# A change to a kernel

A Trainium2 kernel in Tile. Each change is traced through the code before it is run; then its result is given, and at the end why.

## The inputs

From the reference program:

~~~python
D_MODEL = 1024
BATCH = 1
SEQ = 512
DEPTH = 1
N_META = 16
ATT_HEADS = 4
ATT_HEAD_DIM = 64
ATT_V_DIM = 2 * ATT_HEAD_DIM
REC_HEADS = 4
REC_DK = 128
REC_DV = 128
ATT_WIDTH = ATT_HEADS * ATT_V_DIM
REC_WIDTH = REC_HEADS * REC_DV
MIX_WIDTH = ATT_WIDTH + REC_WIDTH
COL_SIZES = (
    ATT_HEADS * 2 * ATT_HEAD_DIM,
    ATT_HEADS * 2 * ATT_HEAD_DIM,
    ATT_WIDTH,
    REC_HEADS * REC_DK,
    REC_HEADS * REC_DK,
    REC_WIDTH,
    REC_WIDTH,
)
IN_COLS = sum(COL_SIZES)
SPLIT_POINTS = tuple(int(v) for v in np.cumsum(COL_SIZES)[:-1])
Q_BLOCK = 128
REC_CHUNK = 64
ROPE_THETA = 10000.0
PEER_HEADS = 8
PEER_QUERY_DIM = 256
N_KEYS = 128
N_EXPERTS = N_KEYS * N_KEYS
PEER_TOPK = 16
PEER_BLOCK = 128
EPS = 1e-6
DEPTH_2 = 4
N_MIXERS = 3
EXPAND = 2
D_INNER = EXPAND * D_MODEL
POOL_WINDOWS = (2, 4, 8, 16)
N_POOL_GROUPS = len(POOL_WINDOWS)
POOL_GROUP = D_INNER // N_POOL_GROUPS
CONV_WIDTH = 3
N_HEADS = 16
QK_NOPE_DIM = 128
QK_ROPE_DIM = 64
Q_LORA_RANK = 384
def setup_inputs(seed=0):
    out = dict(first_inputs(seed))
    for name, value in second_inputs(seed + 1).items():
        if name != "x":
            out[name + "_2"] = value
    return out
def setup_inputs(seed=0):
    import zlib
    import numpy as np
    out = dict(_drawn_inputs(seed))
    spreads = {}
    factors = {'diff_lambda_k2': 4.173,
     'pool_norm_2': 2.777,
     'pool_scale_2': 3.941,
     'conv_norm_2': 2.79,
     'mla_norm_2': 8.0,
     'mla_q_norm_2': 8.0,
     'mla_kv_norm_2': 8.0,
     'final_norm_2': 2.795}
    for name, (base, spread) in spreads.items():
        noise = np.random.default_rng([zlib.crc32(name.encode()), seed]).standard_normal(out[name].shape)
        drawn = base * np.exp(spread * noise) if base else spread * noise
        out[name] = __import__('jax').numpy.asarray(drawn.astype(out[name].dtype))
    for name, factor in factors.items():
        out[name] = (out[name] * factor).astype(out[name].dtype)
    return out
~~~

## The kernel

This version passes the check below. Parts that the changes do not touch are left out, as marked.

~~~python
import math
from contextlib import ExitStack
import numpy as np
import concourse.bass as bass
import concourse.tile as tile
from concourse import mybir
from concourse._compat import with_exitstack
F32 = mybir.dt.float32
F32R = mybir.dt.float32r
F16 = mybir.dt.float16
U32 = mybir.dt.uint32
U16 = mybir.dt.uint16
I32 = mybir.dt.int32
AF = mybir.ActivationFunctionType
OP = mybir.AluOpType
AX = mybir.AxisListType
PSUM = bass.MemoryType.PSUM
DRAM = bass.MemoryType.DRAM
NM = 16
S = 512
T = NM + S
D = 1024
KT = D // 128
H1 = 4
HD = 64
NH2 = 16
EPS = 1e-6
LAM_INIT = 0.8 - 0.6 * math.exp(-0.3 * 0)
ATT_SCALE2 = (128 + 64) ** -0.5
NEG = -1e30
GSCALE = 2.0 ** 14
MAGIC = 12582912.0
SHIFT = 18.0
# ... lines 34 to 45 stand in the diff
for _name, _w in (("cos", T), ("sin", T), ("perm", 128), ("causal", 128), ("lev", 8 * 128),
                  ("invcnt", 64), ("invf", 1)):
    _c[_name] = (_n, _w)
    _n += _w
CST_COLS = _n
_v = {}
_n = 0
for _name, _w in (("mix", 8), ("ffn", 8), ("fin", 8), ("pool0", 8), ("pool1", 8), ("conv", 8),
                  ("mla", 8), ("fin2", 8), ("ps0", 16), ("ps1", 16), ("cw", 48), ("qn", 3),
                  ("kvn", 2), ("lb", 8), ("recn", 4), ("subln", 1), ("lam", 4)):
# ... lines 56 to 67 stand in the diff
               stop=None):
    nc = tc.nc
    vector, scalar, gpsimd, tensor, sync = nc.vector, nc.scalar, nc.gpsimd, nc.tensor, nc.sync
    cp = ctx.enter_context(tc.tile_pool(name="cp", bufs=1))
    hp = ctx.enter_context(tc.tile_pool(name="hp", bufs=1))
    wp = ctx.enter_context(tc.tile_pool(name="wp", bufs=4))
    xp = ctx.enter_context(tc.tile_pool(name="xp", bufs=KT))
    np_ = ctx.enter_context(tc.tile_pool(name="np", bufs=1))
    pm = ctx.enter_context(tc.tile_pool(name="pm", bufs=8, space=PSUM))
    cs = cp.tile([128, CST_COLS - 2 * T - 8 * 128], F32, name="cs")
    vc = cp.tile([128, VEC_COLS], F32, name="vc")
    c0 = _c["perm"][0]
    def ccol(name):
        o, w = _c[name]
        if o > _c["lev"][0]:
            o -= 8 * 128
        return cs[:, o - c0:o - c0 + w]
    def vcol(name, i=0, n=1):
        o, w = _v[name]
        return vc[:, o + i:o + i + n]
    H = hp.tile([128, KT, T], F32, name="H")
    scalar.dma_start(vc, vec)
    l0 = _c["lev"][0]
    h = [H[:, kt, NM:] for kt in range(KT)]
    ident = cp.tile([128, 128], F32, name="ident")
    gpsimd.memset(ident, 1.0)
    gpsimd.affine_select(ident, ident, pattern=[[-1, 128]], base=0, channel_multiplier=1,
                         compare_op=OP.is_equal, fill=0.0)
# ... lines 96 to 99 left out
    mshift = cp.tile([128, 1], F32, name="mshift")
    gpsimd.memset(mshift, -SHIFT)
    def load_x():
        for kt in range(KT):
            sync.dma_start(H[:, kt], xT[kt])
# ... lines 105 to 107 left out
    def ptile():
        return pm.tile([128, 512], F32, name="mm")
    def load_w(src, n=1024, pool=None, bufs=None):
        pool = pool or wp
        raw = wp.tile([128, 1024], F32, name="wraw", bufs=3)
        sync.dma_start(raw[:, :n], src)
        hi = pool.tile([128, 1024], F32R, name="whi", bufs=bufs)
        scalar.copy(hi[:, :n], raw[:, :n])
        lo = pool.tile([128, 1024], F32R, name="wlo", bufs=bufs)
        vector.tensor_sub(lo[:, :n], raw[:, :n], hi[:, :n].bitcast(F32))
        return hi, lo
    def mm3(ps, sh, sl, mh, ml, start, stop):
        tensor.matmul(ps, sh, mh, start=start, stop=False)
        tensor.matmul(ps, sh, ml, start=False, stop=False)
        tensor.matmul(ps, sl, mh, start=False, stop=stop)
    def mm_steps(ps, w, off, x, stride=128):
        hi, lo = w
        us = 3 * x[0][0].shape[1] / 2400.0
        for k, (xh, xl) in enumerate(x):
            o = off + k * stride
            mm3(ps, hi[:, o:o + 128], lo[:, o:o + 128], xh, xl, k == 0, k == len(x) - 1)
            yield us
    def mm_tile(*args, **kw):
        for _ in mm_steps(*args, **kw):
            pass
    def rstd(ss, n, scale):
        p = ss.shape[0]
        t = np_.tile([128, 32], F32, name="rs_t", bufs=2)
        vector.tensor_scalar(t[:p, :n], ss, scale, EPS, op0=OP.mult, op1=OP.add)
        r = np_.tile([128, 32], F32, name="rs_r", bufs=3)
        gpsimd.tensor_tensor(r[:p, :n], t[:p, :n], mhalf[:p, :n], op=OP.pow)
        return r
    def bcast_cols(ps, r, c, n=4, off=0):
        for t in range(n):
            tensor.matmul(ps[:, off + t * 128:off + (t + 1) * 128],
                          r[:, c + t:c + t + 1].to_broadcast([128, 128]), ident, start=True, stop=True)
    def sumsq(tiles, scales=None, two=False):
        acc = None
        n = tiles[0].shape[1]
        for i, t in enumerate(tiles):
            sq = np_.tile([128, T], F32, name="sq", bufs=2)
            scalar.activation(sq[:, :n], t, AF.Square, scale=scales[:, i:i + 1] if scales is not None else 1.0)
            if two and i == len(tiles) - 1:
                return acc, sq
            if acc is None:
                acc = sq
            else:
                a2 = np_.tile([128, T], F32, name="acc", bufs=2)
                gpsimd.tensor_tensor(a2[:, :n], acc[:, :n], sq[:, :n], op=OP.add)
                acc = a2
        return acc
    def norm_r(acc, width):
        ss = ptile()
        parts = acc if isinstance(acc, tuple) else (acc,)
        for t in range(4):
            for p in parts:
                tensor.matmul(ss[:, t:t + 1], p[:, t * 128:(t + 1) * 128], ones[:, 0:1], start=p is parts[0],
                              stop=p is parts[-1])
        return rstd(ss[:, 0:4], 4, 1.0 / width)
    def spread(r):
        pb = ptile()
        bcast_cols(pb, r, 0)
        rb = np_.tile([128, T], F32, name="rb", bufs=2)
        scalar.copy(rb[:, :512], pb)
        return rb[:, :512]
    def split(x32, n=512, tagp="x", pool=None, bufs=None):
        pool = pool or xp
        hi = pool.tile([128, T if tagp == "x" else n], F32R, name=tagp + "h", bufs=bufs)
        lo = pool.tile([128, T if tagp == "x" else n], F32R, name=tagp + "l", bufs=bufs)
        scalar.copy(hi[:, :n], x32)
        vector.tensor_sub(lo[:, :n], x32, hi[:, :n].bitcast(F32))
        return hi[:, :n], lo[:, :n]
    def split_scaled(src, wc, n=512):
# ... lines 181 to 186 left out
        for dp in range(4):
# ... lines 188 to 193 left out
        for _ in out_steps(wsrc, parts):
            pass
    def puller(feed):
        turn = [0]
# ... lines 198 to 218 left out
    def token_mix():
        with tc.tile_pool(name="b1", bufs=1, reuse_waits="tile") as bp:
            def at(name="a"):
                return bp.tile([128, T], F32, name="a", bufs=20)
            pre = {16: load_w(w_in[16])}
# ... lines 224 to 226 left out
            acc = sumsq([H[:, kt] for kt in range(KT)])
# ... lines 228 to 267 left out
            rb = bp.tile([128, T], F32, name="rb1")
# ... lines 269 to 307 left out
            def proj_tok(i, v):
                ws = [load_w(w_tok[i, k2]) for k2 in range(4)]
# ... lines 310 to 321 left out
            def rec_mm(hd):
                pf = yield from proj_all(16 + hd)
                pq = yield from proj_real(12 + hd)
# ... lines 325 to 341 left out
            def rec_head(hd, kf, f, q):
# ... lines 343 to 345 left out
                tiles = [slice(NM + j * 128, NM + (j + 1) * 128) for j in range(4)]
# ... lines 347 to 357 left out
                while b < 512:
# ... lines 359 to 387 left out
                    tp = tv.rearrange("p (n two) -> p n two", two=2)
# ... lines 389 to 426 left out
            def att_proj(hd):
                kT, qT = at(), at()
# ... lines 429 to 432 left out
            def att_scores(kT, qT, i):
# ... lines 434 to 436 left out
                for p in range(2):
                    rows = slice(p * 64, (p + 1) * 64)
# ... lines 439 to 453 left out
                    scalar.activation(s[:, :nk], s[:, :nk], AF.Sigmoid, bias=cf[:, p:p + 1],
                                      scale=rq8[:, i:i + 1], accum_out=cf[:, 4 + p:5 + p])
# ... lines 456 to 460 left out
                vector.scalar_tensor_tensor(w[:, :nk], pr[0][:, :nk], cf[:, 6:7], pr[1][:, :nk],
                                            op0=OP.mult, op1=OP.add)
                return w
            def att_head(hd, kT, qT):
                po = None
                ws = {0: att_scores(kT, qT, 0)}
                yield
                for i in range(4):
                    nk = NM + (i + 1) * 128
                    if i < 3:
                        ws[i + 1] = att_scores(kT, qT, i + 1)
                        yield
                    w = ws.pop(i)
                    pt = ptile()
                    for j in range(i + 1):
                        tensor.transpose(pt[:, j * 128:(j + 1) * 128], w[:, NM + j * 128:NM + (j + 1) * 128], ident)
                    pt2 = ptile()
                    tensor.transpose(pt2[:NM, :128], w[:, :NM], ident)
                    wT = at()
                    scalar.copy(wT[:, :nk - NM], pt[:, :nk - NM])
                    wm = bp.tile([NM, 128], F32, name="wm", bufs=2)
                    scalar.copy(wm, pt2[:NM, :128])
                    yield
                    while 0 not in have:
                        yield
                    po = po or ptile()
                    vs = slice(hd * 128, (hd + 1) * 128)
                    qs = slice(i * 128, (i + 1) * 128)
# ... lines 489 to 492 left out
                yield from head_norm(hd, po, subw)
            heads = [None] * 8
            rgs = [None] * 4
            def head_norm(i, po, wc):
                o = at()
                scalar.copy(o[:, :512], po)
                sq = at()
                gpsimd.tensor_tensor(sq[:, :512], o[:, :512], o[:, :512], op=OP.mult)
                yield
                ss = ptile()
                for t in range(4):
                    tensor.matmul(ss[:, t:t + 1], sq[:, t * 128:(t + 1) * 128], ones[:, 0:1], start=True, stop=True)
# ... lines 505 to 511 left out
            def gate_proj(hd):
                sg = at()
                ps = yield from proj_real(24 + hd)
                silu_to(sg[:, :512], ps, rb[:, NM:])
                rgs[hd] = sg
            vr = bp.tile([128, 5, 512], F32, name="vt", bufs=2)
            va = bp.tile([128, 5, 512], F32, name="vt", bufs=2)
            live, ready, late, have = [], [], [], set()
            def base():
                def throttle():
                    while len(ready) > 1:
# ... lines 523 to 532 left out
                for hd in (2, 3):
                    yield from throttle()
                    p0 = yield from rec_mm(hd)
                    rec_start(hd, *p0)
                    yield from throttle()
                    yield from att_proj(hd - 1)
                yield from throttle()
                yield from att_proj(3)
                for hd in range(4):
                    yield from gate_proj(hd)
                while None in heads[4:]:
                    yield None
                parts = []
                for hd in range(4):
                    o = heads[4 + hd]
                    vector.tensor_tensor(o[:, :512], o[:, :512], rgs[hd][:, :512], op=OP.mult)
                    parts.append(split(o[:, :512]))
                yield from out_steps(w_out[1], parts)
            feed = [base()]
            pull = puller(feed)
            while feed or live or ready:
                while ready and len(live) < 3:
                    live.append(ready.pop(0))
                    pull(START)
                if not live:
                    pull(1.0)
                for g in list(live):
                    if next(g, live) is live:
                        live.remove(g)
                    pull(FILL1)
            accumulate_out(w_out[0], [split(o[:, :512]) for o in heads[:4]])
# ... lines 564 to 570 stand in the diff
                srcs += [u_t[e] for e in range(gr * 8, gr * 8 + 8) if e >= EARLY]
                srcs += [v_t[gr * 4 + q2, half] for half in range(2) for q2 in range(4)]
            ws = []
            def ahead():
                while srcs and len(ws) <= AHEAD:
                    ws.append(load_w(srcs.pop(0)))
            def next_w():
# ... lines 578 to 599 stand in the diff
        def list_scores(c, q):
            ps = ptile()
# ... lines 602 to 666 stand in the diff
                rep = bp.tile([128, 128], F32, name="rep", bufs=2)
                vector.max(tv[:, hd, 0:8], cand[:, hd])
                vector.max_index(tp[:, hd, 0:8], tv[:, hd, 0:8], cand[:, hd])
# ... lines 670 to 750 stand in the diff
            mm_tile(ps[:, :ND], next_w(), 0, xn)
            if e % 2 == 0:
                hid[0] = bp.tile([128, 2, ND], F32, name="hid", bufs=2)
# ... lines 754 to 857 stand in the diff
        parts = []
        for n, gr in enumerate(order):
            if gr * 8 >= EARLY:
                parts = []
                for q in range(8):
                    ps = ptile()
                    mm_tile(ps[:, :ND], next_w(), 0, xn)
                    a = np_.tile([128, T], F32, name="acc", bufs=2)
                    scalar.activation(a[:, :ND], ps[:, :ND], AF.Gelu)
                    parts += weighted([a[:, :ND]], g, q)
                    slot()
            coming = []
            nxt = order[n + 1] if n < 15 else None
            if n < 15:
                g = get_gates(nxt)
            for half in range(2):
                acc = [ptile() for _ in range(4)]
                for q2 in range(4):
                    if half and nxt is not None and nxt * 8 < EARLY:
                        hh = bp.tile([128, 2, ND], F32, name="hh", bufs=2)
                        sync.dma_start(hh, hid_d[nxt * 4 + q2])
                        w = next_w()
                        coming += weighted([hh[:, q] for q in range(2)], g, q2 * 2)
                    else:
                        w = next_w()
                    for q in range(2):
                        mh, ml = parts[q2 * 2 + q]
                        for dt in range(4):
                            sl = slice(q * 512 + dt * 128, q * 512 + (dt + 1) * 128)
                            mm3(acc[dt][:, :ND], w[0][:, sl], w[1][:, sl], mh, ml, q2 + q == 0, q2 * 2 + q == 7)
                    slot()
                for dt in range(4):
# ... lines 890 to 897 stand in the diff
        for kt in range(KT):
            vector.scalar_tensor_tensor(h[kt], h[kt], vcol("fin2", kt), rb, op0=OP.mult, op1=OP.mult)
    def pool_layer(L):
        with tc.tile_pool(name="pl", bufs=1, reuse_waits="tile") as bp:
            pre = [load_w(pw_in[L, c]) for c in range(2)]
            if L == 0:
                w12 = bp.tile([128, KT], F32, name="w12")
                vector.tensor_tensor(w12, vcol("fin", 0, KT), vcol("pool0", 0, KT), op=OP.mult)
            else:
                w12 = vcol("pool1", 0, KT)
            xw = [split_scaled(h[kt], w12[:, kt:kt + 1]) for kt in range(KT)]
            rb = None
            if L == 0:
                acc0 = sumsq(h)
                acc1 = bp.tile([128, 512], F32, name="acc1")
                vector.tensor_copy(acc1, acc0[:, :512])
                acc = sumsq(h, vcol("fin", 0, KT))
            else:
                acc = sumsq(h)
            def first_norm():
                ss = ptile()
                for t in range(4):
                    ts_ = slice(t * 128, (t + 1) * 128)
                    tensor.matmul(ss[:, t:t + 1], acc1[:, ts_], ones[:, 0:1], start=True, stop=True)
                    tensor.matmul(ss[:, 4 + t:5 + t], acc[:, ts_], ones[:, 0:1], start=True, stop=True)
                sc = bp.tile([128, 16], F32, name="sc")
                r1 = rstd(ss[:, 0:4], 4, 1.0 / D)
                vector.tensor_tensor(sc[:, 0:4], r1[:, 0:4], r1[:, 0:4], op=OP.mult)
                vector.tensor_tensor(sc[:, 4:8], sc[:, 0:4], ss[:, 4:8], op=OP.mult)
                r2 = rstd(sc[:, 4:8], 4, 1.0 / D)
                vector.tensor_tensor(sc[:, 8:12], r1[:, 0:4], r2[:, 0:4], op=OP.mult)
                return sc[:, 8:12], r1
            def first_apply(r1):
                rb1 = spread(r1)
                for kt in range(KT):
                    vector.scalar_tensor_tensor(h[kt], h[kt], vcol("fin", kt), rb1, op0=OP.mult, op1=OP.mult)
            def u_mm(g, c):
                wt = pre.pop(0) if pre else load_w(pw_in[L, g * 4 + c])
                ps = ptile()
                mm_tile(ps, wt, 0, xw)
                return ps
            def u_pool(g, ps):
                w = WINDOWS[g]
                u = bp.tile([128, T], F32, name="u", bufs=4)
                gpsimd.memset(u[:, :NM], 0.0)
                vector.tensor_tensor(u[:, NM:], ps, rb, op=OP.mult)
                s, k = u, 1
                while k < w:
                    s2 = bp.tile([128, T], F32, name="s", bufs=3)
                    lo = 2 * k - 1
                    vector.tensor_tensor(s2[:, lo:], s[:, lo:], s[:, lo - k:T - k], op=OP.add)
                    s, k = s2, 2 * k
                p = bp.tile([128, 512], F32, name="p", bufs=2)
                vector.scalar_tensor_tensor(p, s[:, NM:], 1.0 / w, u[:, NM:], op0=OP.mult, op1=OP.subtract)
                f = bp.tile([128, 16], F32, name="f", bufs=2)
                vector.tensor_tensor(f[:, :w], s[:, NM:NM + w], ccol("invcnt")[:, g * 16:g * 16 + w], op=OP.mult)
                vector.tensor_tensor(p[:, :w], f[:, :w], u[:, NM:NM + w], op=OP.subtract)
                return split(p, tagp="pp", pool=bp, bufs=6)
            def z_mm(g, c):
                wt = load_w(pw_in[L, 16 + g * 4 + c])
                ps = ptile()
                mm_tile(ps, wt, 0, xw)
                return ps
            def z_part(g, first):
                res = []
                for c in range(4):
                    ps = first if first is not None and c == 0 else z_mm(g, c)
                    z = bp.tile([128, 512], F32, name="zz", bufs=5)
                    vector.tensor_tensor(z, ps, rb, op=OP.mult)
                    scalar.activation(z, z, AF.Silu)
                    res.append(z)
                return res
            def grp_part(g, pooled, z):
                res = []
                for c2 in range(2):
                    wt = load_w(pw_grp[L, g, c2])
                    for e in range(2):
                        c = 2 * c2 + e
                        ps = ptile()
                        mm_tile(ps, wt, e * 512, pooled)
                        vector.scalar_tensor_tensor(z[c], ps, vcol("ps%d" % L, g * 4 + c), z[c], op0=OP.mult, op1=OP.mult)
                        res.append(split(z[c], tagp="mx", pool=bp, bufs=6))
# ... lines 980 to 983 left out
            else:
                r = norm_r(acc, D)
            pz = z_mm(0, 0)
            rb = spread(r)
# ... lines 988 to 998 left out
    def conv_layer():
        with tc.tile_pool(name="cl", bufs=1, reuse_waits="tile") as bp:
            pre = {c: load_w(cw_in[c]) for c in (16, 32)}
            xw = [split_scaled(h[kt], vcol("conv", kt)) for kt in range(KT)]
            acc = sumsq(h)
# ... lines 1004 to 1011 left out
            done = {}
# ... lines 1013 to 1017 left out
            rb = spread(r)
# ... lines 1019 to 1045 left out
    def mla_layer():
        with tc.tile_pool(name="ml", bufs=1, reuse_waits="tile") as bp:
            def tt():
                return bp.tile([128, 512], F32, name="t", bufs=16)
            pre = [load_w(mw_in[c]) for c in range(2)]
            xw = [split_scaled(h[kt], vcol("mla", kt)) for kt in range(KT)]
            acc = sumsq(h)
# ... lines 1053 to 1055 left out
                t1 = np_.tile([128, T], F32, name="sq", bufs=2)[:, :512]
# ... lines 1057 to 1086 left out
            for c in range(6):
                if c == 4:
                    r = norm_r(acc, D)
                if c == 5:
                    rb = spread(r)
# ... lines 1092 to 1106 left out
                sg = np_.tile([128, T], F32, name="sq", bufs=2)
# ... lines 1108 to 1186 left out
            def unit_a(e, i):
                nk = (i + 1) * 128
                qs = slice(i * 128, (i + 1) * 128)
                rows = slice((e % 2) * 64, (e % 2) * 64 + 64)
# ... lines 1191 to 1199 left out
                scalar.activation(s[:, :nk], ps[:, :nk], AF.Sigmoid, bias=cf[:, 1:2], scale=rqs[:, i:i + 1],
                                  accum_out=cf[:, 2:3])
# ... lines 1202 to 1204 left out
            def unit_b(e, i):
                s = st[e, i]
                nk = (i + 1) * 128
                pt = ptile()
# ... lines 1209 to 1223 left out
            def base():
# ... lines 1225 to 1272 left out
    steps = [("mix", token_mix), ("peer", peer), ("pool0", lambda: pool_layer(0)), ("conv", conv_layer), ("mla", mla_layer),
# ... lines 1274 to 1278 left out
        if stop is None or name in stop:
# ... lines 1280 to 1351 left out
    a["w_q"] = _tiles(g["peer_w_query"][0], 8)
# ... lines 1353 to 1381 left out
def kernel(**inputs):
# ... lines 1383 to 1388 left out
    for name in _ARGS:
        arrays[f"in_{name}_dram"] = packed[name]
        args.append(nc.dram_tensor(f"in_{name}_dram", packed[name].shape, mybir.dt.from_np(packed[name].dtype),
                                   kind="ExternalInput").ap())
    args.append(nc.dram_tensor("out_0_dram", (KT, 128, S), F32, kind="ExternalOutput").ap())
# ... lines 1394 to 1398 left out
~~~

## The check

Each version is built for the chip and then run in the instruction-level simulator with its race detector on. The run must end, and the outputs must be finite and agree with the reference within bounds. A version can fail by a data race, a semaphore race, a deadlock, NaN or inf, wrong values, a read of memory that it has not written, or a refusal by the build. The simulator fills memory that was never written with NaN and refuses most reads of bytes that still belong to an earlier tile. Tile gives a tile its slot at its first write; tiles of one tag take their slots in the order in which the code first writes them, while other ready work may be reordered; a deadlock over slots is found when the kernel is built.

## Change 1, to the kernel above

~~~diff
--- before.py
+++ after.py
@@ -34,12 +34,14 @@
 FILL = 1.8
 FILL1 = 1.1
 START = 2.0
-SIDE = 3.8
+SIDE = 2.6
 AHEAD = 2
-GROUPS = 1.6
-EARLY = 88
-NG = 64
-ND = 512 - NG
+EARLY = 80
+FEW_EARLY = 32
+ROWS = 3
+HB = 8
+GB = 16
+ND = 384
 WINDOWS = (2, 4, 8, 16)
 _c = {}
 _n = 0
@@ -56,12 +58,7 @@
     _v[_name] = (_n, _w)
     _n += _w
 VEC_COLS = _n
-SEGS = []
-_o = 0
-for _a in range(8):
-    SEGS.append((_a, _o, 16 // (_a + 1)))
-    _o += 16 // (_a + 1)
-NCAND = _o + 8
+NCAND = 80
 @with_exitstack
 def tile_model(ctx: ExitStack, tc: tile.TileContext, xT, cst, vec, pos, w_in, w_tok, w_out, w_q, subk,
                u_t, v_t, u_rows, v_rows, pw_in, pw_grp, pw_out, cw_in, cw_out, mw_in, mw_q, mw_k, mw_v, mw_out, out,
@@ -564,7 +561,7 @@
     def peer():
         with tc.tile_pool(name="ped", bufs=1, space=DRAM, reuse_waits="tile") as dp:
             hid_d = dp.tile([EARLY // 2, 128, 2, ND], F32, name="hid_d")
-            g_d = dp.tile([16, 128, ND // 32, 8, 32], F32, name="g_d")
+            g_d = dp.tile([16, 128, ND // GB, 8, GB], F32, name="g_d")
             order = list(range(EARLY // 8, 16)) + list(range(EARLY // 8))
             srcs = [u_t[e] for e in range(EARLY)]
             for gr in order:
@@ -578,22 +575,77 @@
                 ahead()
                 return ws.pop(0)
             with tc.tile_pool(name="pg", bufs=1, reuse_waits="tile") as gp:
+                few = Few(gp)
                 with tc.tile_pool(name="pe", bufs=1, reuse_waits="tile") as bp:
-                    few = peer_early(gp, bp, hid_d, g_d, ahead, next_w)
+                    with tc.manual_schedule():
+                        xn = peer_early(bp, hid_d, g_d, ahead, next_w, few)
                 with tc.tile_pool(name="pv", bufs=1, reuse_waits="tile") as bp:
                     with tc.manual_schedule():
-                        peer_late(gp, bp, hid_d, g_d, order, next_w, *few)
-    def peer_early(gp, bp, hid_d, g_d, ahead, next_w):
-        sk = bp.tile([128, 16, 128], F32, name="sk")
+                        peer_late(bp, hid_d, g_d, order, next_w, xn, few)
+    class Few:
+        def __init__(self, gp):
+            self.gp = gp
+            self.xg = gp.tile([128, 1024], F32, name="xg")
+            self.gi = gp.tile([128, 128], I32, name="gi")
+            self.gg = gp.tile([128, 128], F32, name="gg")
+            self.done = 0
+            self.steps = None
+        def start(self):
+            self.steps = self.run()
+        def upto(self, n):
+            while self.steps is not None and self.done < n:
+                if next(self.steps, None) is None:
+                    self.steps = None
+                else:
+                    self.done += 1
+        def run(self):
+            gp = self.gp
+            hid = gp.tile([128, 128], F32, name="hidg")
+            act = gp.tile([128, 128], F32, name="actg")
+            y = gp.tile([128, 1024], F32, name="yg")
+            rows = []
+            def fetch(n):
+                table, j = (u_rows, n) if n < 128 else (v_rows, n - 128)
+                t = gp.tile([128, 1024], F32, name="row", bufs=ROWS)
+                gpsimd.indirect_dma_start(out=t, out_offset=None, in_=table,
+                                          in_offset=bass.IndirectOffsetOnAxis(ap=self.gi[:, j:j + 1], axis=0))
+                rows.append(t)
+            for n in range(ROWS - 1):
+                fetch(n)
+            for n in range(256):
+                if n + ROWS - 1 < 256:
+                    fetch(n + ROWS - 1)
+                t = rows.pop(0)
+                j = n % 128
+                if n < 128:
+                    vector.scalar_tensor_tensor(t, t, 1.0, self.xg, op0=OP.mult, op1=OP.mult, accum_out=hid[:, j:j + 1])
+                    if j % 16 == 15:
+                        js = slice(j - 15, j + 1)
+                        scalar.activation(act[:, js], hid[:, js], AF.Gelu)
+                        vector.tensor_tensor(act[:, js], act[:, js], self.gg[:, js], op=OP.mult)
+                elif j == 0:
+                    vector.tensor_scalar(y, t, act[:, j:j + 1], None, op0=OP.mult)
+                else:
+                    vector.scalar_tensor_tensor(y, t, act[:, j:j + 1], y, op0=OP.mult, op1=OP.add)
+                yield n + 1
+            for q in range(2):
+                ps = ptile()
+                for kt in range(4):
+                    c = (q * 4 + kt) * 128
+                    tensor.transpose(ps[:, kt * 128:(kt + 1) * 128], y[:, c:c + 128], ident)
+                hs = H[:, q * 4:(q + 1) * 4, NM + ND:]
+                vector.tensor_tensor(hs, hs, ps.rearrange("p (k t) -> p k t", k=4), op=OP.add)
+    def peer_early(bp, hid_d, g_d, ahead, next_w, few):
+        sk = bp.tile([128, 16, 128], F32, name="stg", bufs=2)
         sync.dma_start(sk, subk)
         pre = [load_w(w_q[c]) for c in range(2)]
         xw = [split_scaled(h[kt], vcol("ffn", kt)) for kt in range(KT)]
         acc = sumsq(h)
-        iota50 = bp.tile([128, NCAND], F32, name="iota50")
-        gpsimd.iota(iota50, pattern=[[1, NCAND]], base=0, channel_multiplier=0,
+        iotax = bp.tile([128, 128, HB], F16, name="iotax")
+        gpsimd.iota(iotax, pattern=[[1, 128], [0, HB]], base=0, channel_multiplier=0,
                     allow_small_or_imprecise_dtypes=True)
-        iota16 = bp.tile([128, 128], F16, name="iota16")
-        gpsimd.iota(iota16, pattern=[[1, 128]], base=0, channel_multiplier=0,
+        iotaa = bp.tile([128, 16, 16], F16, name="iotaa")
+        gpsimd.iota(iotaa, pattern=[[1, 16], [0, 16]], base=0, channel_multiplier=0,
                     allow_small_or_imprecise_dtypes=True)
         sv = [bp.tile([128, 8, 2, 16], F32, name="sv%d" % t) for t in range(4)]
         si = [bp.tile([128, 8, 2, 16], U32, name="si%d" % t) for t in range(4)]
@@ -602,65 +654,76 @@
             for t in range(4):
                 tensor.matmul(ps[:, t * 128:(t + 1) * 128], q[:, t * 128:(t + 1) * 128], sk[:, c, :],
                               start=True, stop=True)
-            for t in range(4):
-                p = ps[:, t * 128:(t + 1) * 128]
-                v8 = sv[t][:, c // 2, c % 2]
-                i8 = si[t][:, c // 2, c % 2]
-                rep = bp.tile([128, 128], F32, name="rep", bufs=2)
-                vector.max(v8[:, 0:8], p)
-                vector.max_index(i8[:, 0:8], v8[:, 0:8], p)
-                vector.match_replace(rep, v8[:, 0:8], p, -3.0e38)
-                vector.max(v8[:, 8:16], rep)
-                vector.max_index(i8[:, 8:16], v8[:, 8:16], rep)
+            def take():
+                for t in (3, 0, 1, 2):
+                    p = ps[:, t * 128:(t + 1) * 128]
+                    v8 = sv[t][:, c // 2, c % 2]
+                    i8 = si[t][:, c // 2, c % 2]
+                    rep = bp.tile([128, 128], F32, name="rep", bufs=2)
+                    vector.max(v8[:, 0:8], p)
+                    vector.max_index(i8[:, 0:8], v8[:, 0:8], p)
+                    vector.match_replace(rep, v8[:, 0:8], p, -3.0e38)
+                    vector.max(v8[:, 8:16], rep)
+                    vector.max_index(i8[:, 8:16], v8[:, 8:16], rep)
+                    yield 1.7
+            return take()
+        xn = []
+        def experts_x():
+            pt = None
+            for kt in range(KT):
+                t = np_.tile([128, T], F32, name="sq", bufs=2)
+                vector.scalar_tensor_tensor(t[:, :512], h[kt], vcol("ffn", kt), rb[0], op0=OP.mult, op1=OP.mult)
+                xn.append(split(t[:, :ND], ND))
+                if kt % 4 == 0:
+                    pt = ptile()
+                tensor.transpose(pt[:, kt % 4 * 128:(kt % 4 + 1) * 128], t[:, ND:512], ident)
+                if kt % 4 == 3:
+                    scalar.copy(few.xg[:, (kt - 3) * 128:(kt + 1) * 128], pt)
+        side = []
+        def some(us):
+            while us > 0 and side:
+                c = next(side[0], None)
+                if c is None:
+                    side.pop(0)
+                else:
+                    us -= c
+        rb, r = [None], [None]
+        ws = list(pre)
         last = None
         for c in range(16):
-            w = pre[c] if c < 2 else load_w(w_q[c])
+            if c + 2 < 16:
+                ws.append(load_w(w_q[c + 2]))
+            else:
+                ahead()
+            if c == 5:
+                r[0] = norm_r(acc, D)
+            if c == 6:
+                rb[0] = spread(r[0])
             ps = ptile()
-            mm_tile(ps, w, 0, xw)
-            if c == 4:
-                r = norm_r(acc, D)
-            if c == 5:
-                rb = spread(r)
+            mm_tile(ps, ws.pop(0), 0, xw)
             if last is not None:
-                list_scores(c - 1, last)
-            last = bp.tile([128, 512], F32, name="qT", bufs=3)
+                side.append(list_scores(c - 1, last))
+            last = bp.tile([128, 512], F32, name="qT", bufs=2)
             scalar.copy(last, ps)
-        xn = []
-        if NG:
-            xd = [bp.tile([128, 4, 128], F32, name="qT", bufs=3) for _ in range(2)]
-            xg = gp.tile([128, 1024], F32, name="xg")
-            gi = gp.tile([128, 64], I32, name="gi")
-            gg = gp.tile([128, 64], F32, name="gg")
-        for kt in range(KT):
-            t = np_.tile([128, T], F32, name="sq", bufs=2)
-            vector.scalar_tensor_tensor(t[:, :512], h[kt], vcol("ffn", kt), rb, op0=OP.mult, op1=OP.mult)
-            xn.append(split(t[:, :ND], ND))
-            if NG:
-                for q in range(2):
-                    gpsimd.tensor_copy(xd[kt // 4][:, kt % 4, q * NG:(q + 1) * NG], t[:, ND:512])
-        ahead()
-        list_scores(15, last)
-        iT = bp.tile([128, ND], F32, name="iT")
-        jT = bp.tile([128, ND], F32, name="jT")
-        gT = bp.tile([128, ND], F32, name="gT")
-        gL = bp.tile([128, ND], F32, name="gL")
+            some(4.0)
+        experts_x()
+        side.append(list_scores(15, last))
+        iT = bp.tile([128, ND], F16, name="iT")
+        jT = bp.tile([128, ND], F16, name="jT")
+        gT = bp.tile([128, ND], F16, name="gT")
+        gL = bp.tile([128, ND], F16, name="gL")
         def topk(tt):
             svt = sv[tt]
-            sf = bp.tile([128, 8, 2, 16], F32, name="sf", bufs=1)
+            sf = bp.tile([128, 8, 2, 16], F16, name="sf", bufs=1)
             vector.tensor_copy(sf, si[tt])
             cand = bp.tile([128, 8, NCAND], F32, name="cand", bufs=1)
-            ecand = bp.tile([128, 8, NCAND], F32, name="ecand", bufs=1)
-            for a, off, nb in SEGS:
-                vector.tensor_tensor(cand[:, :, off:off + nb], svt[:, :, 0, a:a + 1].to_broadcast([128, 8, nb]),
-                                     svt[:, :, 1, 0:nb], op=OP.add)
-                vector.scalar_tensor_tensor(ecand[:, :, off:off + nb],
-                                            sf[:, :, 0, a:a + 1].to_broadcast([128, 8, nb]), 128.0,
-                                            sf[:, :, 1, 0:nb], op0=OP.mult, op1=OP.add)
-            vector.tensor_tensor(cand[:, :, NCAND - 8:], svt[:, :, 0, 8:16],
-                                 svt[:, :, 1, 0:1].to_broadcast([128, 8, 8]), op=OP.add)
-            vector.scalar_tensor_tensor(ecand[:, :, NCAND - 8:], sf[:, :, 0, 8:16], 128.0,
-                                        sf[:, :, 1, 0:1].to_broadcast([128, 8, 8]), op0=OP.mult, op1=OP.add)
-            yield 4.0
+            vector.tensor_tensor(cand[:, :, 0:16], svt[:, :, 0, 0:1].to_broadcast([128, 8, 16]), svt[:, :, 1, :], op=OP.add)
+            vector.tensor_tensor(cand[:, :, 16:72].rearrange("p h (a b) -> p h a b", b=8),
+                                 svt[:, :, 0, 1:8].rearrange("p h (a o) -> p h a o", o=1).to_broadcast([128, 8, 7, 8]),
+                                 svt[:, :, 1, None, 0:8].to_broadcast([128, 8, 7, 8]), op=OP.add)
+            vector.tensor_tensor(cand[:, :, 72:80], svt[:, :, 0, 8:16], svt[:, :, 1, 0:1].to_broadcast([128, 8, 8]),
+                                 op=OP.add)
+            yield 1.6
             tv = bp.tile([128, 8, 16], F32, name="tv", bufs=1)
             tp = bp.tile([128, 8, 16], U32, name="tp", bufs=1)
             for hd in range(8):
@@ -670,81 +733,105 @@
                 vector.match_replace(rep[:, :NCAND], tv[:, hd, 0:8], cand[:, hd], -3.0e38)
                 vector.max(tv[:, hd, 8:16], rep[:, :NCAND])
                 vector.max_index(tp[:, hd, 8:16], tv[:, hd, 8:16], rep[:, :NCAND])
-                yield 0.65
-            tpf = bp.tile([128, 8, 16], F32, name="tpf", bufs=1)
-            vector.tensor_copy(tpf, tp)
-            ex = bp.tile([128, 8, 16], F32, name="ex", bufs=1)
-            for hd in range(8):
-                for k in range(16):
-                    junk = bp.tile([128, NCAND], F32, name="junk", bufs=2)
-                    vector.scalar_tensor_tensor(junk, iota50, tpf[:, hd, k:k + 1], ecand[:, hd],
-                                                op0=OP.is_equal, op1=OP.mult, accum_out=ex[:, hd, k:k + 1])
-                yield 2.8
-            exi = bp.tile([128, 3, 128], I32, name="exi", bufs=1)
-            ij = bp.tile([128, 3, 128], F32, name="ij", bufs=1)
-            vector.tensor_copy(exi[:, 0], ex.rearrange("p h k -> p (h k)"))
-            if NG and tt == 3:
-                vector.tensor_copy(gi[64:], exi[64:, 0, 64:])
-                gpsimd.dma_start(gi[:64], exi[64:, 0, :64])
-            vector.tensor_scalar(exi[:, 1], exi[:, 0], 127, None, op0=OP.bitwise_and)
-            vector.tensor_scalar(exi[:, 2], exi[:, 0], 7, None, op0=OP.logical_shift_right)
-            vector.tensor_copy(ij[:, 0], exi[:, 2])
-            vector.tensor_copy(ij[:, 1], exi[:, 1])
+                yield 1.5
+            rci = bp.tile([128, 2, 128], U32, name="rci", bufs=1)
+            rc = bp.tile([128, 2, 128], F32, name="rc", bufs=1)
+            tpv = tp.rearrange("p h k -> p (h k)")
+            vector.tensor_scalar(rci[:, 0], tpv, 3, None, op0=OP.logical_shift_right)
+            vector.tensor_scalar(rci[:, 1], tpv, 7, None, op0=OP.bitwise_and)
+            vector.tensor_copy(rc, rci)
+            e9 = bp.tile([128, 128], F32, name="e9", bufs=1)
+            ab = bp.tile([128, 2, 8, 16], F16, name="ab", bufs=1)
+            abv = ab.rearrange("p x h k -> p x (h k)")
+            vector.scalar_tensor_tensor(e9, rc[:, 0], 9.0, rc[:, 1], op0=OP.is_equal, op1=OP.mult)
+            vector.tensor_sub(rc[:, 1], rc[:, 1], e9)
+            yield 1.2
+            b8 = bp.tile([128, 128], F32, name="b8", bufs=1)
+            vector.tensor_scalar(b8, rc[:, 0], 1.0, 8.0, op0=OP.is_equal, op1=OP.mult)
+            vector.tensor_add(abv[:, 1], rc[:, 1], b8)
+            vector.tensor_scalar(rc[:, 0], rc[:, 0], -1.0, 0.0, op0=OP.add, op1=OP.max)
+            vector.tensor_add(abv[:, 0], rc[:, 0], e9)
+            yield 0.8
+            ij = bp.tile([128, 3, 128], F32, name="ij", bufs=2)
+            sh4 = [128, 8, 16, 16]
+            for x in range(2):
+                eq = bp.tile([128, 8, 16, 16], F16, name="eq", bufs=1)
+                vector.tensor_tensor(eq, ab[:, x, :, None, :].to_broadcast(sh4), iotaa[:, None, :, :].to_broadcast(sh4),
+                                     op=OP.is_equal)
+                vector.tensor_tensor(eq, eq, sf[:, :, x, :].rearrange("p h (a o) -> p h a o", o=1).to_broadcast(sh4),
+                                     op=OP.mult)
+                yield 3.3
+                vector.tensor_reduce(ij[:, x].rearrange("p (h k) -> p h k", h=8), eq.rearrange("p h a k -> p h k a"),
+                                     axis=AX.X, op=OP.add)
+                yield 2.2
+            if tt == 3:
+                exf = bp.tile([128, 128], F32, name="e9", bufs=1)
+                vector.scalar_tensor_tensor(exf, ij[:, 0], 128.0, ij[:, 1], op0=OP.mult, op1=OP.add)
+                vector.tensor_copy(few.gi, exf)
             gt = ij[:, 2].rearrange("p (h k) -> p h k", h=8)
             sh = [128, 8, 16]
             vector.tensor_tensor(gt, tv, tv[:, :, 0:1].to_broadcast(sh), op=OP.subtract)
-            scalar.activation(gt, gt, AF.Sigmoid, bias=mshift, scale=r[:, tt:tt + 1])
+            scalar.activation(gt, gt, AF.Sigmoid, bias=mshift, scale=r[0][:, tt:tt + 1])
+            yield 0.5
             z = bp.tile([128, 16], F32, name="z", bufs=2)
             vector.tensor_reduce(z[:, 0:8], gt, axis=AX.X, op=OP.add)
             vector.reciprocal(z[:, 8:16], z[:, 0:8])
-            vector.tensor_tensor(gt, gt, z[:, 8:16].rearrange("p (h o) -> p h o", o=1).to_broadcast(sh), op=OP.mult)
-            if NG and tt == 3:
-                vector.tensor_copy(gg[64:], ij[64:, 2, 64:])
-                gpsimd.dma_start(gg[:64], ij[64:, 2, :64])
-            yield 4.0
-            pt = ptile()
-            for a in range(3):
-                tensor.transpose(pt[:, a * 128:(a + 1) * 128], ij[:, a], ident)
-            n = min(ND - tt * 128, 128)
-            ts_ = slice(tt * 128, tt * 128 + n)
-            scalar.copy(iT[:, ts_], pt[:, 0:n])
-            scalar.copy(jT[:, ts_], pt[:, 128:128 + n])
-            scalar.activation(gT[:, ts_], pt[:, 256:256 + n], AF.Copy, scale=GSCALE)
-            g16 = bp.tile([128, 128], F16, name="g16", bufs=1)
-            vector.tensor_copy(g16[:, :n], gT[:, ts_])
-            vector.tensor_sub(gL[:, ts_], gT[:, ts_], g16[:, :n])
-            yield 0.5
-        def hot(n):
-            oj = bp.tile([128, 128], F16, name="oj", bufs=16)
-            oi = bp.tile([128, 2, 128], F16, name="oi", bufs=16)
-            gpsimd.tensor_scalar(oj, iota16, jT[:, n:n + 1], None, op0=OP.is_equal)
-            if n % 2:
+            if tt == 3:
+                gt = few.gg.rearrange("p (h k) -> p h k", h=8)
+            vector.tensor_tensor(gt, ij[:, 2].rearrange("p (h k) -> p h k", h=8),
+                                 z[:, 8:16].rearrange("p (h o) -> p h o", o=1).to_broadcast(sh), op=OP.mult)
+            yield 0.6
+            if tt == 3:
+                few.start()
+                return
+            ts_ = slice(tt * 128, tt * 128 + 128)
+            def turn():
+                pt = ptile()
+                for a in range(3):
+                    tensor.transpose(pt[:, a * 128:(a + 1) * 128], ij[:, a], ident)
+                scalar.copy(iT[:, ts_], pt[:, 0:128])
+                scalar.copy(jT[:, ts_], pt[:, 128:256])
+                scalar.activation(gT[:, ts_], pt[:, 256:384], AF.Copy, scale=GSCALE)
+                scalar.activation(gf[tt], pt[:, 256:384], AF.Copy, scale=GSCALE)
+            gf[tt] = bp.tile([128, 128], F32, name="gf", bufs=2)
+            pend.append(turn)
+        gf = {}
+        def all_gates(tt):
+            ts_ = slice(tt * 128, tt * 128 + 128)
+            vector.tensor_sub(gL[:, ts_], gf.pop(tt), gT[:, ts_])
+            yield 0.3
+            for nb in range(tt * 128 // GB, (tt + 1) * 128 // GB):
+                yield from gates(nb)
+        def gates(nb):
+            stg = bp.tile([128, 128, GB], F32, name="stg", bufs=2)
+            for h8 in range(GB // HB):
+                ns = slice(nb * GB + h8 * HB, nb * GB + (h8 + 1) * HB)
+                sh = [128, 128, HB]
+                oj = bp.tile([128, 128, HB], F16, name="oj", bufs=2)
+                oe = bp.tile([128, 128, HB], F16, name="oe", bufs=1)
+                oi = [bp.tile([128, 128, HB], F16, name="oi%d" % q, bufs=2) for q in range(2)]
+                vector.tensor_tensor(oj, iotax, jT[:, None, ns].to_broadcast(sh), op=OP.is_equal)
+                vector.tensor_tensor(oe, iotax, iT[:, None, ns].to_broadcast(sh), op=OP.is_equal)
+                yield 1.2
                 for q, g in enumerate((gT, gL)):
-                    vector.tensor_scalar(oi[:, q], iota16, iT[:, n:n + 1], g[:, n:n + 1], op0=OP.is_equal, op1=OP.mult)
-            else:
-                oe = bp.tile([128, 128], F16, name="oe", bufs=4)
-                vector.tensor_scalar(oe, iota16, iT[:, n:n + 1], None, op0=OP.is_equal)
-                for q, g in enumerate((gT, gL)):
-                    scalar.activation(oi[:, q], oe, AF.Copy, scale=g[:, n:n + 1])
-            return oj, oi
-        def gates(nb):
-            stg = bp.tile([128, 128, 32], F32, name="stg", bufs=2)
-            def dense(q4, ohs):
-                ps = ptile()
-                for q, (oj, oi) in enumerate(ohs):
-                    pq = ps[:, q * 128:(q + 1) * 128]
-                    tensor.matmul(pq, oj, oi[:, 0], start=True, stop=False)
-                    tensor.matmul(pq, oj, oi[:, 1], start=False, stop=True)
-                scalar.activation(stg[:, :, q4 * 4:(q4 + 1) * 4].rearrange("p i n -> p n i"),
-                                  ps.rearrange("p (n i) -> p n i", n=4), AF.Copy, scale=1.0 / GSCALE)
-                if q4 == 7:
-                    sync.dma_start(g_d[:, :, nb].rearrange("b p i n -> p b (i n)"),
-                                   stg.rearrange("p (b i) n -> p b (i n)", b=16))
-            for q4 in range(8):
-                ohs = [hot(nb * 32 + q4 * 4 + q) for q in range(4)]
-                pend.append(lambda q4=q4, ohs=ohs: dense(q4, ohs))
-                yield
-        pend, ready = [], []
+                    vector.tensor_tensor(oi[q], oe, g[:, None, ns].to_broadcast(sh), op=OP.mult)
+                def dense(oj=oj, oi=oi, h8=h8, q4=0):
+                    ps = ptile()
+                    for q in range(4):
+                        pq = ps[:, q * 128:(q + 1) * 128]
+                        n = q4 * 4 + q
+                        tensor.matmul(pq, oj[:, :, n], oi[0][:, :, n], start=True, stop=False)
+                        tensor.matmul(pq, oj[:, :, n], oi[1][:, :, n], start=False, stop=True)
+                    o = h8 * HB + q4 * 4
+                    scalar.activation(stg[:, :, o:o + 4].rearrange("p i n -> p n i"),
+                                      ps.rearrange("p (n i) -> p n i", n=4), AF.Copy, scale=1.0 / GSCALE)
+                    if o + 4 == GB:
+                        sync.dma_start(g_d[:, :, nb].rearrange("b p i n -> p b (i n)"),
+                                       stg.rearrange("p (b i) n -> p b (i n)", b=16))
+                for q4 in range(HB // 4):
+                    pend.append(lambda q4=q4, f=dense: f(q4=q4))
+                yield 1.2
+        pend = []
         hid = [None]
         def u_tile(e):
             ps = ptile()
@@ -754,104 +841,35 @@
             scalar.activation(hid[0][:, e % 2], ps[:, :ND], AF.Gelu)
             if e % 2:
                 scalar.dma_start(hid_d[e // 2], hid[0])
-        tiles = (3, 0, 1, 2)
-        def all_topk():
-            for tt in tiles:
-                yield from topk(tt)
-                ready.append(tt)
-        def all_gates():
-            for tt in tiles:
-                for nb in range(tt * 4, min(tt * 4 + 4, ND // 32)):
-                    while tt not in ready:
-                        yield None
-                    for _ in gates(nb):
-                        yield 1
-        tk, gs = all_topk(), all_gates()
-        us, groups = -4.0, 0.0
+        side += [topk(3), topk(0), topk(1), all_gates(0), topk(2), all_gates(1), all_gates(2)]
         for e in range(EARLY):
-            us += SIDE
-            groups += GROUPS
-            while groups > 0:
-                c = next(gs, 0)
-                if c is None:
-                    groups = min(groups, 1.0)
-                    break
-                if c == 0:
-                    break
-                groups -= 1
-                us -= 1.2
-            while us > 0:
-                us -= next(tk, 1000.0)
             now, pend[:] = pend[:], []
             u_tile(e)
             for f in now:
                 f()
-            if NG and e in (2, 3):
-                pt = ptile()
-                for q in range(4):
-                    tensor.transpose(pt[:, q * 128:(q + 1) * 128], xd[e - 2][:, q], ident)
-                scalar.copy(xg[:, (e - 2) * 512:(e - 1) * 512], pt)
-        for _ in tk:
-            pass
-        for c in gs:
-            while pend:
-                pend.pop(0)()
-        while pend:
-            pend.pop(0)()
-        return (xn,) + ((xg, gi, gg) if NG else (None,) * 3)
-    def peer_late(gp, bp, hid_d, g_d, order, next_w, xn, xg, gi, gg):
-        def gathered():
-            hid = bp.tile([128, 64], F32, name="hidg")
-            act = bp.tile([128, 64], F32, name="actg")
-            y = bp.tile([128, 1024], F32, name="yg")
-            vector.memset(y, 0.0)
-            rows = []
-            def fetch(n):
-                table, j = (u_rows, n) if n < 64 else (v_rows, n - 64)
-                t = bp.tile([128, 1024], F32, name="row", bufs=3)
-                gpsimd.indirect_dma_start(out=t, out_offset=None, in_=table,
-                                          in_offset=bass.IndirectOffsetOnAxis(ap=gi[:, j:j + 1], axis=0))
-                rows.append(t)
-            for n in range(2):
-                fetch(n)
-            for n in range(128):
-                if n + 2 < 128:
-                    fetch(n + 2)
-                t = rows.pop(0)
-                j = n % 64
-                if n < 64:
-                    vector.scalar_tensor_tensor(t, t, 1.0, xg, op0=OP.mult, op1=OP.mult, accum_out=hid[:, j:j + 1])
-                    if j % 16 == 15:
-                        js = slice(j - 15, j + 1)
-                        scalar.activation(act[:, js], hid[:, js], AF.Gelu)
-                        vector.tensor_tensor(act[:, js], act[:, js], gg[:, js], op=OP.mult)
-                else:
-                    vector.scalar_tensor_tensor(y, t, act[:, j:j + 1], y, op0=OP.mult, op1=OP.add)
-                yield n
-            fold = hid
-            vector.tensor_tensor(fold, ident[:, :64], ident[:, 64:], op=OP.add)
-            ps = ptile()
-            for kt in range(KT):
-                tensor.matmul(ps[:, kt * 64:(kt + 1) * 64], y[:, kt * 128:(kt + 1) * 128], fold, start=True, stop=True)
-            for kt in range(KT):
-                vector.tensor_tensor(h[kt][:, ND:], h[kt][:, ND:], ps[:, kt * 64:(kt + 1) * 64], op=OP.add)
-        few = gathered() if NG else iter(())
-        slots = [0.0]
+            few.upto(min(few.done + 1, int((e + 1) * FEW_EARLY / EARLY)))
+            some(SIDE)
+        while side or pend:
+            now, pend[:] = pend[:], []
+            for f in now:
+                f()
+            some(2.4)
+        return xn
+    def peer_late(bp, hid_d, g_d, order, next_w, xn, few):
+        slots = [0, few.done]
         def slot():
-            slots[0] += 128.0 / (256 - EARLY - 6)
-            while slots[0] > 0:
-                next(few, None)
-                slots[0] -= 1.0
+            slots[0] += 1
+            few.upto(slots[1] + (256 - slots[1]) * slots[0] // (256 - EARLY - 6))
         def weighted(srcs, g, q):
             ms = []
             for src in srcs:
                 m = np_.tile([128, T], F32, name="sq", bufs=2)
-                vector.tensor_tensor(m[:, :ND].rearrange("p (a b) -> p a b", b=32),
-                                     src.rearrange("p (a b) -> p a b", b=32), g[:, :, q + len(ms), :], op=OP.mult)
+                vector.tensor_tensor(m[:, :ND].rearrange("p (a b) -> p a b", b=GB),
+                                     src.rearrange("p (a b) -> p a b", b=GB), g[:, :, q + len(ms), :], op=OP.mult)
                 ms.append(m)
             return [split(m[:, :ND], ND, tagp="m", pool=bp, bufs=12) for m in ms]
         def get_gates(g):
-            t = bp.tile([128, ND // 32, 8, 32], F32, name="g", bufs=2)
+            t = bp.tile([128, ND // GB, 8, GB], F32, name="g", bufs=2)
             sync.dma_start(t, g_d[g])
             return t
         g = get_gates(order[0])
@@ -890,8 +908,7 @@
                     hd = h[half * 4 + dt][:, :ND]
                     vector.tensor_tensor(hd, hd, acc[dt][:, :ND], op=OP.add)
             parts = coming
-        for _ in few:
-            pass
+        few.upto(10 ** 6)
     def final_norm():
         rb = ptile()
         bcast_cols(rb, norm_r(sumsq(h, two=True), D), 0)
~~~

### Trace

1. The hunks, in order.
- Constants: `EARLY` 80, `ND` 384, `GB` 16, `HB` 8, `ROWS` 3, `SIDE` 2.6, `NCAND` 80; `SEGS` goes.
- `peer`: `g_d` becomes [16,128,24,8,16]; `Few(gp)` is built; `peer_early` moves under `manual_schedule`.
- `Few`: gathers rows for 128 tokens (tags `row`, `hidg`, `actg`, `yg` in `gp`).
- `peer_early`, queries: `sk` joins tag `stg`; `list_scores` returns a generator that keeps its PSUM tile; weight prefetch is rewritten; `experts_x` is added.
- `topk`: new candidate grid, index decoding, one-hot lookup, `few.gi`, `few.gg`, deferred `turn`.
- `gates`: batched F16 one-hots, deferred `dense`.
- `peer_late`: `slot` paces `few`; views use `GB`.

2. Candidate grid. Columns 0..15 are a=0, b=0..15; 16..71 are a=1..7, b=0..7; 72..79 are a=8..15, b=0. The total is 16+56+8 = 80. A top-16 pair needs (a+1)(b+1) ≤ 16, so a=1 needs b ≤ 7, and nothing is lost.
Decoding: position 13 gives row 1, low 5; `b8` is 8, so b=13, and a=max(0,0)=0. Position 70 gives row 8, low 6: a=7, b=6. Position 75 gives row 9, low 3: `e9`=3, b=3-3=0, a=8+3=11. All are right.

3. Lookup. `iotaa` holds a along its third axis. `eq` compares the chosen position with a, multiplies by `sf` (an index up to 127, exact in F16), and the reduce runs over a into F32 `ij`. Only one term is nonzero. The operands have three free dimensions, which is what the Trainium skill's Vector state page gives for its two-tensor layout (three 3-D patterns). `exf` = 128·i + j stays below 16384, exact in F32. `exf` shares the one-slot tag `e9`; the last read of the former `e9` is `vector.tensor_add(abv[:, 0], rc[:, 0], e9)`, earlier in the code. Closed.

4. Are `iT`, `jT` and `gf` written before `all_gates` reads them? `turn` is only queued in `pend` at the end of `topk(0)`. The side order puts all of `topk(1)`, about 27.7 units at roughly 2.6 per trip, before `all_gates(0)`, so a `pend` flush lies between. Likewise `topk(1)` is followed by `topk(2)` before its gates, and `topk(2)` by `all_gates(1)`. `gf` has two slots; its third tile comes after `gf.pop(0)` has been read. `ij` has two slots and `turn(0)` has run before `topk(2)` needs its slot. Closed.

5. Gates slots. Within one trip `some(2.6)` takes at most three 1.2 steps: 2.6, 1.4, 0.2, -1.0. The worst trip is `oi` of block k, `oj` of k+1, `oi` of k+1: two blocks unflushed, and `oj` and both `oi` tags have two slots. The next trip flushes both before writing more. `stg` holds two blocks per tile and also has two slots; `sk` takes one, but its last use is the matmuls of `list_scores(15, last)`, issued before the first `stg` write. `dense` binds `oj`, `oi`, `h8` as defaults, and `stg`, `nb` belong to one `gates` call. The drain's `some(2.4)` takes fewer steps. Closed.

6. PSUM pressure from delayed `take`. Each projection adds four 1.7 steps; `some(4.0)` runs three. After c=15, 60 steps are queued and 45 done, so `ls11` (three steps left) and `ls12` to `ls14` are live: four tiles. `experts_x` has one live at a time, and `list_scores(15)` makes five. With `u_tile` that is six of eight banks. A strictly rotating allocator would want `ls11`'s bank at the second `experts_x` tile, but the pool hands out free slots, and `po` in `att_head` also outlives many later tiles. Closed.

7. Weight prefetch. `wp` has `bufs=4`. At c=13 the list ends as [14, 15]. At c=14 the code runs `ahead()`, whose `while srcs and len(ws) <= AHEAD` loads e0, e1, e2 into the other list. That makes five live pairs against four slots, and the first write of e2's `whi` is traced before `mm_tile(ps, ws.pop(0), 0, xw)` of c=14. Is this a cycle?
The ScalarE copy for e2 waits for the PE matmuls on weight 14. Those need weight 14 (copied and subtracted earlier in the code), `xw`, and a PSUM bank. Banks live then: 39 steps done, so `ls9` to `ls12`, four, and one for this product; three stay free. None of these comes from later ScalarE or VectorE work. `lo` of e2 waits in the same way. So the engines' queues, each in code order, contain no cycle; ScalarE and VectorE only stall. If `manual_schedule` demanded slots in one global code order, the build would stop here; the printed lines do not say that it does.

8. `Few`. `row` has three slots: two are prefetched, and trip n fetches n+2 after row n-1 has been consumed, so three are live. n=0 fetches 2, n=128 fetches 130, n=253 fetches 255. `self.gi` and `self.gg` are written in `topk(3)` before `few.start()`; `xg` is copied in `experts_x`. `hid` columns are all filled before each 16-column Gelu; `act` is complete by n=127; `y` is first written at n=128 by `tensor_scalar`, so no memset is needed. The Trainium skill's DMA page assigns indirect DMA to GpSimd, where `fetch` issues it.
The end transposes `y` (tokens by features) and adds into `H[:, ..., NM + 384:]`, shape [128,4,128], with one PSUM input. In `peer_late` there are 48+128 = 176 slots; from slot 171 `upto` passes 256, so the tail runs while four `acc` banks are live, and two more fit. Its H columns are disjoint from `[:, :ND]`.

9. Gates arithmetic. `gT` is the F16 rounding of g·2^14, at most 16384. `gL` is `gf - gT`, also F16, so the high and low parts survive. Multiplying by 0 or 1 is exact. Four products share one PSUM bank, but each start/stop pair finishes before the next starts, which the Trainium skill's PSUM rule on `first_mm` permits. `g_d` slices are [16,128,8,16], matching the `stg` view with 128 floats per (p, b); `weighted` views both sides as 24×16.

10. Space. In bytes per partition, `pe` falls from about 94,552 to 71,808 and `gp` rises from 4,608 to 22,528: 99,160 becomes 94,336. In the late phase 100,352 becomes 90,112. Closed.

11. Remaining slots. `xn` reuses the eight `xh`/`xl` slots after the last `xw` matmul at c=15. `sq` tiles in `experts_x` are released by their split and transpose. `qT` has two, and the matmuls on the old `last` come before the first write of the new one. `r[0]` and `rb[0]` are set at c=5 and c=6, before use. `hid_d` has 40 entries for the 80 early `u_tile` calls.

12. Weighing. Data flow, decoding and slot counts hold. The riskiest new access is the fifth weight tile at c=14; it closes because `mm_tile` on weight 14 depends on nothing behind that copy. The forecast is a pass, with a slot deadlock at the build as the main alternative.

Verdict before the run: it passes the check (chance of passing: 60 in 100).

### Result

The version passed the check. It also gave the right result on a Trainium2 chip.

## Why change 1 passed

A near version read memory that it had not written, or went out of bounds:

~~~text
RuntimeError: Attempt to read data for sbuf tensor jT_4037 (id: 579) accessed memory that's potentially conflicting with
  - a_2616 (line 219, id: 346)
~~~

From that version to this one:

~~~diff
--- before.py
+++ after.py
@@ -637,5 +637,5 @@
                 vector.tensor_tensor(hs, hs, ps.rearrange("p (k t) -> p k t", k=4), op=OP.add)
     def peer_early(bp, hid_d, g_d, ahead, next_w, few):
-        sk = bp.tile([128, 16, 128], F32, name="sk")
+        sk = bp.tile([128, 16, 128], F32, name="stg", bufs=2)
         sync.dma_start(sk, subk)
         pre = [load_w(w_q[c]) for c in range(2)]
@@ -753,5 +753,5 @@
             vector.tensor_add(abv[:, 0], rc[:, 0], e9)
             yield 0.8
-            ij = bp.tile([128, 3, 128], F32, name="ij", bufs=1)
+            ij = bp.tile([128, 3, 128], F32, name="ij", bufs=2)
             sh4 = [128, 8, 16, 16]
             for x in range(2):
@@ -793,6 +793,11 @@
                 scalar.copy(jT[:, ts_], pt[:, 128:256])
                 scalar.activation(gT[:, ts_], pt[:, 256:384], AF.Copy, scale=GSCALE)
-                vector.scalar_tensor_tensor(gL[:, ts_], pt[:, 256:384], GSCALE, gT[:, ts_], op0=OP.mult, op1=OP.subtract)
+                scalar.activation(gf[tt], pt[:, 256:384], AF.Copy, scale=GSCALE)
+            gf[tt] = bp.tile([128, 128], F32, name="gf", bufs=2)
             pend.append(turn)
+        gf = {}
+        def all_gates(tt):
+            ts_ = slice(tt * 128, tt * 128 + 128)
+            vector.tensor_sub(gL[:, ts_], gf.pop(tt), gT[:, ts_])
             yield 0.3
             for nb in range(tt * 128 // GB, (tt + 1) * 128 // GB):
@@ -837,17 +842,17 @@
             if e % 2:
                 scalar.dma_start(hid_d[e // 2], hid[0])
-        side += [topk(tt) for tt in (3, 0, 1, 2)]
+        side += [topk(3), topk(0), topk(1), all_gates(0), topk(2), all_gates(1), all_gates(2)]
         for e in range(EARLY):
             now, pend[:] = pend[:], []
             u_tile(e)
+            for f in now:
+                f()
             few.upto(min(few.done + 1, int((e + 1) * FEW_EARLY / EARLY)))
             some(SIDE)
-            for f in now:
-                f()
         while side or pend:
-            some(5.0)
             now, pend[:] = pend[:], []
             for f in now:
                 f()
+            some(2.4)
         return xn
     def peer_late(bp, hid_d, g_d, order, next_w, xn, few):
~~~

The easiest break is `gates` reading `jT` before `turn` has written it. `turn` holds `scalar.copy(jT[:, ts_], pt[:, 128:256])` and is only queued by `pend.append(turn)`; the first reader is the `oj` compare, `jT[:, None, ns]`.

In the near version `topk` went from `pend.append(turn)` and `yield 0.3` straight into `gates`, and each trip ran `some(SIDE)` before its `f()` calls. If budget remained, the same `some` reached the read. If not, the next trip took `turn` into `now` but again ran `some` first. Either way the read came before the write. The message fits: `jT_4037` was read while its bytes could still belong to `a_2616`, by its name a tile of the earlier mixing layer's tag `a`.

Two edits keep it right. The list `side += [topk(3), topk(0), topk(1), all_gates(0), topk(2), all_gates(1), all_gates(2)]` puts 27.7 units of `topk(1)` between `turn` for tile 0 and its readers, against `SIDE` 2.6. Moving the `f()` loop ahead of `some(SIDE)` flushes the queue first. For tiles 1 and 2, a whole `all_gates` lies between. `ij` and `gf` have two slots each, which leaves slack for this delay. The deciding rule, bytes written before they are read, comes from the message and the code order.

The trace in hindsight. The forecast was right. Step 4 decided it: it asked whether `iT`, `jT` and `gf` are written before `all_gates` reads them and closed on the order of `side`. Step 5 closed the companion risk: at most two unflushed one-hot blocks against two slots.

One wording slips: step 3 puts a along the third axis of `iotaa`, but `pattern=[[1, 16], [0, 16]]` lays it along the tile's second axis. It is the third only in the broadcast view `iotaa[:, None, :, :]`, so the step's conclusion stands. Recounted and agreeing: 27.7 units in `topk`, 45 of 60 list steps, five weight pairs at c=14, 176 slots, and the space totals 94,336 and 90,112 bytes.

Step 12 ranked the fifth weight pair as riskiest, while the near run failed at the `jT` read. Steps 6 and 7 rested partly on a guess about the builder (which free bank it hands out, what `manual_schedule` demands); the passing build settles both for this kernel.

To carry over. When a producer is queued for later and its consumer is a paced generator, find the earliest point at which the consumer can run and check that the queue is flushed before it on every budget. Count the slots that the delay keeps alive.
